# A change to a kernel

A Trainium2 kernel in raw Bass. Each change is traced through the code before it is run; then its result is given, and at the end why.

## The inputs

From the reference program:

~~~python
D_MODEL = 1024
BATCH = 1
SEQ = 256
DEPTH = 2
HEAD_DIM = 64
ROT_DIM = HEAD_DIM // 4
ROPE_THETA = 500000.0
NORM_EPS = 1e-6
NEG_INF = -1e30
MOBA_HEADS = 8
MOBA_BLOCK = 256
MOBA_TOPK = 3
MOBA_Q_CHUNK = 32
NSA_HEADS = 8
NSA_KV_HEADS = 2
NSA_GROUP = NSA_HEADS // NSA_KV_HEADS
NSA_CMP_LEN = 32
NSA_CMP_STRIDE = 16
NSA_CMP_HIDDEN = 256
NSA_SEL_BLOCK = 64
NSA_SEL_TOPK = 16
NSA_WINDOW = 512
NSA_Q_CHUNK = 32
NSA_FORCE = 1e4
DIFF_HEADS = 8
DIFF_QK_DIM = HEAD_DIM
DIFF_V_DIM = 2 * HEAD_DIM
DIFF_Q_CHUNK = 128
FFN_HIDDEN = -(-8 * D_MODEL // (3 * 256)) * 256
MOBA_W = MOBA_HEADS * HEAD_DIM
NSA_Q_W = NSA_HEADS * HEAD_DIM
NSA_KV_W = 3 * 2 * NSA_KV_HEADS * HEAD_DIM
NSA_GATE_W = 3 * NSA_HEADS
SPARSE_IN = 3 * MOBA_W + NSA_Q_W + NSA_KV_W + NSA_GATE_W
SPARSE_SPLITS = [MOBA_W, 2 * MOBA_W, 3 * MOBA_W, 3 * MOBA_W + NSA_Q_W, 3 * MOBA_W + NSA_Q_W + NSA_KV_W]
SPARSE_OUT = MOBA_W + NSA_Q_W
DIFF_OUT = DIFF_HEADS * DIFF_V_DIM
GRID_W = 64
CTX_LEN = 256
def setup_inputs(seed=0):
    out = dict(first_inputs(seed))
    for name, value in second_inputs(seed + 1).items():
        if name != "x":
            out[name + "_2"] = value
    return out
def setup_inputs(seed=0):
    import zlib
    import numpy as np
    out = dict(_drawn_inputs(seed))
    spreads = {}
    factors = {'attn_norm': 4.057,
     'moba_q_norm': 8.0,
     'moba_k_norm': 8.0,
     'nsa_q_norm': 8.0,
     'nsa_k_norm': 8.0,
     'nsa_cmp_pos': 7.296,
     'diff_q_norm': 8.0,
     'diff_k_norm': 8.0,
     'diff_out_norm': 5.885,
     'ctx_2': 4.216,
     'norm_g_2': 4.592,
     'pool_scale_2': 8.0,
     'attn_q_g_2': 28.529,
     'attn_k_g_2': 27.093,
     'final_g_2': 8.243}
    for name, (base, spread) in spreads.items():
        noise = np.random.default_rng([zlib.crc32(name.encode()), seed]).standard_normal(out[name].shape)
        drawn = base * np.exp(spread * noise) if base else spread * noise
        out[name] = __import__('jax').numpy.asarray(drawn.astype(out[name].dtype))
    for name, factor in factors.items():
        out[name] = (out[name] * factor).astype(out[name].dtype)
    return out
~~~

## The kernel

This version passes the check below. Parts that the changes do not touch are left out, as marked.

~~~python
from contextlib import ExitStack
import numpy as np
import concourse.bass as bass
from concourse import mybir
F32 = mybir.dt.float32
F32R = mybir.dt.float32r
BF16 = mybir.dt.bfloat16
I32 = mybir.dt.int32
ALU = mybir.AluOpType
ACT = mybir.ActivationFunctionType
AX = mybir.AxisListType.X
P = 128
D = 1024
S = 256
TT = S // P
KT = D // P
F1 = 2816
F2 = 4096
HD = 64
# ... lines 20 to 22 left out
EPS = 1e-6
# ... lines 24 to 78 left out
def build(nc, x, c, positions, ada_w, ada_b, attn_norm, ffn_norm, ffn_w_gate, ffn_w_up, ffn_w_down,
# ... lines 80 to 85 left out
    with stack:
        def sb(name, shape, dt=F32):
            return stack.enter_context(nc.sbuf_tensor(name, shape, dt))
        sems = {}
        def sem(name):
            if name not in sems:
                sems[name] = stack.enter_context(nc.semaphore(name))
            return sems[name]
        res = sb("res", [P, 2, TT, D])
        hT = sb("hT", [P, 2, KT, S], F32R)
        hT_hi, hT_lo = hT[:, 0], hT[:, 1]
# ... lines 97 to 102 left out
        ring = sb("ring", [P, 2, 2048])
        modrow = sb("modrow", [P, 6, 256])
# ... lines 105 to 111 left out
        modT = sb("modT", [P, 4, 2, 2, 2, KT])
        modA = sb("modA", [P, 4, 2, 2, KT])
# ... lines 114 to 122 left out
        mark = sb("mark", [P, 4])
        stat = sb("stat", [P, 64])
        rstat = sb("rstat", [P, 64])
# ... lines 126 to 131 stand in the diff
        rowmax = sb("rowmax", [P, 2, 4])
        coef = sb("coef", [P, 2, 4])
# ... lines 134 to 139 left out
        ps = stack.enter_context(nc.psum_tensor("ps", [P, 8, 512], F32))
# ... lines 141 to 150 left out
        TO_ROWS, TO_HIDDEN = (6, 0, 1, 3), (6, 3, 2, 4)
# ... lines 152 to 158 left out
        xn = wk(12288, 2048).rearrange("p (t n) -> p t n", t=TT)
        full = wk(14336, 2048).rearrange("p (k n) -> p k n", k=KT)
# ... lines 161 to 173 left out
        kvc = wk(0, 2048).rearrange("p (t n) -> p t n", t=TT)
# ... lines 175 to 181 left out
        def seg(name, kind, srcs, count, width=1024):
# ... lines 183 to 199 left out
        for s_ in range(2):
# ... lines 201 to 214 left out
        def unit_source(s_, i):
            kind = s_["kind"]
# ... lines 217 to 230 left out
        CMP_RAW = by_name["out0"]["base"]
# ... lines 232 to 242 left out
        for s_ in segs:
            if s_["kind"] in ("pair", "up"):
                tag = s_["name"][2:]
                hid_base[tag] = n_
                n_ += s_["count"] // 2 if s_["kind"] == "pair" else s_["count"]
        hid_done, hact_done, hid_sum = sem("hid_done"), sem("hact_done"), sem("hid_sum")
        sum_base, n_ = {}, 0
        for s_ in segs:
            if s_["kind"] in ("pair", "up"):
                sum_base[s_["name"][2:]] = n_
                n_ += s_["count"]
# ... lines 254 to 259 left out
        adab = [ada_b[0:1], ada_b[1:2], ada_b_2[0:1], ada_b_2[1:2]]
        w1c = nsa_cmp_w1[0].rearrange("s l d e -> s (l d) e").rearrange("s (k p) e -> s p k e", p=P)
        def ring_at(g, j):
# ... lines 263 to 272 stand in the diff
        ring_used = sem("ring_used")
        mod_rows, ada_turn, mod_ready, bias_landed = sem("mod_rows"), sem("ada_turn"), sem("mod_ready"), sem("bias_landed")
        x_full = [sem("x_full0"), sem("x_full1")]
# ... lines 276 to 283 stand in the diff
            last_use[slot] = r
        def ring_view(r):
            kind, n = ring_slot[r]
            if kind == "early":
                return wk((r - EARLY.start) * 2048, 2048)
            return wk(8192 + 2048 * n, 2048) if kind == "x" else ring[:, n, :]
        def ring_landed(r):
            kind, n = ring_slot[r]
            return {"early": early_full, "x": x_full, "ring": ring_full}[kind][n], 16 * slot_use[r]
        def ring_dma(eng, r):
# ... lines 294 to 300 left out
            at = v * D
            src = adaw[l][2 * b * P:(2 * b + 2) * P, :].rearrange("(k p) n -> p k n", p=P)[:, :, at:at + D]
# ... lines 303 to 316 left out
        NORMS = [(0, 0, 0), (0, 0, 1), (0, 1, 0), (0, 1, 1), (0, 2, 0), (0, 2, 1), (1, 2, 0), (1, 2, 1),
                 (1, 3, 0), (0, 3, 0), (0, 3, 1)]
        RESIDUALS_BEFORE = [0, 1, 2, 3, 4, 5, 6, 7, 8, 8, 9, 10]
        GATES = [(0, 0, 0), (0, 0, 1), (1, 0, 0), (1, 0, 1), (2, 0, 0), (2, 0, 1), (2, 1, 0), (2, 1, 1), (3, 0, 0), (3, 0, 1)]
# ... lines 321 to 323 left out
        T_BANKS = [TO_HIDDEN if n in (1, 3, 5, 7, 10) else TO_ROWS for n in range(len(NORMS))]
        PLAIN = (4, 6)
        def q_groups(stage):
# ... lines 327 to 341 left out
            k = [([src[:, t, h * P:(h + 1) * P] for src in (kvc, kvl) for t in range(TT)], kt3[:, h, :]) for h in range(4)]
# ... lines 343 to 345 left out
        def att(stage):
# ... lines 347 to 350 left out
            a.taken, a.mixed = sem(f"a{stage}_taken"), sem(f"a{stage}_mixed")
            a.steps = {0: 12, 1: 8, 3: 8}[stage]
# ... lines 353 to 359 stand in the diff
            if stage == 1:
                a.mix = wk(base, 2 * a.width).rearrange("p (b m n) -> p b m n", b=2, m=1)
                base += 2 * a.width
            a.pt = wk(base, 2 * a.maps * a.width).rearrange("p (b m n) -> p b m n", b=2, m=a.maps)
            a.scale = float(HD2 if stage == 3 else HD) ** -0.5
# ... lines 365 to 391 left out
        def _(sp):
# ... lines 393 to 403 left out
            sp.dma_start(res[:, 0, :, :], x[0].rearrange("(t p) n -> p t n", p=P)).then_inc(xl, 16)
# ... lines 405 to 416 left out
            def compression_dma(j):
                before = CMP_RAW + j - 4
                sp.wait_ge(lo_ready, 2 * (before + 1))
                slot = (CMP_RAW + j) % 4
                dst = wraw[:, slot, :].rearrange("p (k e) -> p k e", k=8)
                sp.dma_start(dst, w1c[j % 2][:, (j // 2) * 8:(j // 2 + 1) * 8, :]).then_inc(raw_full[slot], 16)
            sp.wait_ge(ring_used, 4)
            for s_ in segs:
# ... lines 425 to 442 left out
                for i in range(s_["count"]):
                    weight_dma(s_, i)
                    if s_["name"] == "up0" and i == 7:
                        sp.dma_start(res[:, 1, :, :], ctx_2[0].rearrange("(t p) n -> p t n", p=P)).then_inc(sem("ctx_landed"), 16)
            sp.dma_start(final_g, final_g_2.rearrange("(a n) -> a n", a=1).to_broadcast([P, D])).then_inc(sem("final_landed"), 16)
            for t in range(TT):
                for h in range(2):
                    cols = slice(512 * h, 512 * h + 512)
                    sp.wait_ge(sem("out_ready"), 2 * t + h + 1)
                    sp.dma_start(out[0, t * P:(t + 1) * P, cols], xn[:, t, cols]).then_inc(sem("stored"), 16)
            sp.wait_ge(sem("stored"), 32 * TT)
        @block.scalar
        def _(act):
# ... lines 456 to 462 left out
            def link(ins):
                chained[0] += 1
                ins.then_inc(chain, 1)
                act.wait_ge(chain, chained[0])
            def ring_fill(upto):
                while ring_next[0] < min(upto, RING_UNITS):
                    ring_dma(act, ring_next[0])
                    ring_next[0] += 1
            def ada_step(n=1):
                for _ in range(n):
                    g, j = STEP_PLAN[step_no[0]]
                    step_no[0] += 1
                    ring_fill(ring_at(g, j) + 3)
            def bias(l):
                for strm in range(2 if l >= 2 else 1):
# ... lines 478 to 485 stand in the diff
                if u >= 2:
                    act.wait_ge(unit_done, u - 1)
                if s_["kind"] == "down":
                    act.wait_ge(hid_done, hid_base[s_["name"][4:]] + i + 1)
                    at = 512 * i
                    nc.scalar.activation(act_hi[:, u % 2, :], hid[:, at:at + 512], ACT.Copy)
                w = unit_width(s_)
                for h in range(2):
                    part = slice(h * w // 2, (h + 1) * w // 2)
                    nc.scalar.activation(whi[:, u % 2, part], raw_view(u)[:, part], ACT.Copy).then_inc(hi_ready, 1)
# ... lines 496 to 499 left out
            def hidden_out(s_, i):
                u = s_["base"] + i
                tag = s_["name"][2:]
                if s_["kind"] == "pair":
# ... lines 504 to 515 left out
            def stream(name, hold_last=False):
                s_ = by_name[name]
                if s_["kind"] == "down":
                    act.wait_ge(hid_done, hid_base[name[4:]] + s_["count"])
                first, many, off = STREAM_PLAN.get(name, (0, 0, 0))
                fill_at, fill_to = BESIDE_FILL.get(name, (-1, 0))
                for i in range(s_["count"]):
                    if i < s_["count"] - 2:
                        split_unit(s_["base"] + i + 2)
                    if s_["kind"] != "down":
                        hidden_out(s_, i)
                    if i == s_["count"] - 2 or i == s_["count"] - 1 and not hold_last:
                        split_unit(s_["base"] + i + 2)
                    if 0 <= i - off < 4 * many:
# ... lines 530 to 535 stand in the diff
                act.wait_ge(dve_emptied, dve_count[panel + 1])
                for v, q in zip(views, squares_of(views, sq)):
                    nc.scalar.activation(q, v, ACT.Square).then_inc(head_squares, 1)
            def row_segment(name, hold_last=True, ada=False, heads=None, beside=None, own=False):
                s_ = by_name[name]
                for i in range(s_["count"]):
                    if ada:
                        ada_step()
                    if not (hold_last and i == s_["count"] - 1) and not (own and i >= s_["count"] - 2):
                        split_unit(s_["base"] + i + 2)
                    if i == 0 and heads is not None:
                        square_heads(*heads)
                    if beside is not None:
                        beside(i)
            def held_split(name):
                s_ = by_name[name]
                split_unit(s_["base"] + s_["count"] + 1)
            def panel_rows(rows, col, width):
                act.wait_ge(tile0_done, ROW_PANELS.index(panel_no[0]) + 1)
                for h in range(2):
                    w = min(512, width - 512 * h)
                    nc.scalar.activation(rows[:, 0, col + 512 * h:col + 512 * h + w], ps[:, D_BANKS[h], 0:w], ACT.Copy).then_inc(act_emptied, 1)
            def next_panel():
                panel_no[0] += 1
            def norm_rows():
                n = norm_no[0]
                norm_no[0] += 1
                strm = NORMS[n][0] if n < len(NORMS) else 0
# ... lines 564 to 567 left out
                junk = full.rearrange("p (q a) n -> p q (a n)", q=4)
                for t in range(TT):
                    for h in range(2):
                        if n > 0:
# ... lines 572 to 584 stand in the diff
                                                   bias=shift, scale=modA[:, l, strm, f, k:k + 1])
                    link(ins)
                    nc.scalar.activation(hT_hi[:, 2 * b:2 * b + 2, :], full[:, 2 * b:2 * b + 2, :], ACT.Copy).then_inc(sem("hT_hi_act"), 1)
# ... lines 588 to 592 left out
            def gate():
# ... lines 594 to 597 left out
                for h in range(2):
                    act.wait_ge(gate_psum, 2 * e + h + 1)
                    nc.scalar.activation(gate_b[:, 512 * h:512 * h + 512], ps[:, D_BANKS[h], :], ACT.Copy).then_inc(gate_copied, 1)
            def turns(stage, first=0, last=None):
                for g, (_, dst) in list(enumerate(q_groups(stage)))[first:last]:
                    if g % 2 == 0:
                        act.wait_ge(sem(f"turned{stage}"), g + 1)
                        d = dst if len(dst.shape) == 2 else dst.rearrange("p a b -> p (a b)")
                        nc.scalar.activation(d, ps[:, TURN_BANKS[g % 4], :], ACT.Copy).then_inc(sem(f"turn_act{stage}"), 1)
            def attention(stage, beside=None):
                a = ATT[stage]
                def exps(i):
# ... lines 610 to 615 left out
                    for m in range(2):
# ... lines 617 to 621 left out
                        for lo, hi, r in spans:
                            col = 4 * i + 2 * m + r if stage != 3 else 2 * i + m
                            bias = rowmax[:, i % 2, 2 * m + r:2 * m + r + 1] if stage != 3 else rowmax[:, i % 2, m:m + 1]
                            ins = nc.scalar.activation(a.p[:, i % 2, m, lo:hi], ps[:, bank, lo:hi], ACT.Exp, bias=bias,
                                                       scale=a.scale, accum_out=rowsum[:, col:col + 1])
                    ins.then_inc(a.exps, 1)
                def copy_pt(i):
# ... lines 629 to 637 left out
                    nc.scalar.activation(dst, src, ACT.Copy).then_inc(a.pT, 1)
# ... lines 639 to 647 left out
            def out_turn(stage):
                for b in range(4):
                    act.wait_ge(sem(f"out_turned{stage}"), b + 1)
                    nc.scalar.activation(hT_hi[:, 2 * b:2 * b + 2, :], ps[:, H_BANKS[b], :].rearrange("p (k n) -> p k n", k=2), ACT.Copy).then_inc(sem(f"out_hi{stage}"), 1)
# ... lines 652 to 677 left out
            def doubled_keys(i):
                if i == 1:
                    nc.scalar.activation(gsig[:, :, :], r0[:, :, 2816:2840], ACT.Exp, scale=-1.0).then_inc(sem("gsig_exp"), 1)
# ... lines 681 to 689 left out
            row_segment("in0_1", heads=(0, 0), beside=doubled_keys, ada=True, own=True)
# ... lines 691 to 702 left out
            def compression(i):
                if i == 4:
                    act.wait_ge(sem("cmp_shift"), 1)
                    nc.scalar.activation(cmp_s, cmp_s, ACT.Exp, scale=float(HD) ** -0.5).then_inc(sem("cmp_exp"), 1)
                if i in (8, 10):
# ... lines 708 to 714 stand in the diff
            held_split("out0")
            stream("up0")
            stream("down0", hold_last=True)
            next_panel()
            norm()
            held_split("down0")
            for n in range(3):
                row_segment(f"in1_{n}", heads=(1, n - 1) if n else None, beside=(lambda i: ring_fill(38) if i == 1 else None) if n == 0 else None)
                panel_rows(r1, 1024 * n, 1024)
                next_panel()
# ... lines 725 to 730 stand in the diff
            out_turn(1)
            def next_vector(i):
# ... lines 733 to 738 stand in the diff
            bias(2)
            held_split("out1")
            stream("up1")
            stream("down1", hold_last=True)
            next_panel()
            for s_ in range(2):
                act.wait_ge(unit_done, panel_end[9 if s_ == 0 else 11])
                act.dma_start(wk(0, 2048), pool_mats).then_inc(sem("pool_landed"), 16)
                act.dma_start(wk(2048, D), pool_scale_2[0:1].to_broadcast([P, D])).then_inc(sem("pool_landed"), 16)
# ... lines 748 to 787 stand in the diff
            stream("up3")
            stream("down3")
# ... lines 790 to 792 left out
        def _(dve):
            chained = [0]
            chain = sem("dve_chain")
# ... lines 796 to 799 left out
            def link(ins):
                chained[0] += 1
                ins.then_inc(chain, 1)
                dve.wait_ge(chain, chained[0])
            def vector_out(g):
# ... lines 805 to 813 stand in the diff
            def ada_step(n=1):
                for _ in range(n):
                    g, j = STEP_PLAN[step_no[0]]
                    step_no[0] += 1
                    if j == 3:
                        vector_out(g)
            def columns(l, f):
                dve.wait_ge(ada_turn, 2 * l + f + 1)
                for strm in range(2 if l >= 2 else 1):
                    src = ps[:, ADA_BANK, :].rearrange("p (w q j r) -> p w q j r", w=2, q=2, r=32)[:, :, :, :, strm]
                    for w in range(2):
                        dst = modT[:, l, strm, f, w, :].rearrange("p (j q) -> p q j", q=2)
                        ins = nc.vector.tensor_copy(dst, src[:, w])
                link(ins)
                g = 16 * f + 8 * l if l < 2 else 32 + (l - 2) * 16 + 8 * f
                for strm in range(2 if l >= 2 else 1):
                    ins = nc.vector.scalar_tensor_tensor(out=modA[:, l, strm, f, :], in0=modT[:, l, strm, f, 1, :], scalar=1.0,
                                                         in1=paramT[:, g:g + 8], op0=ALU.add, op1=ALU.mult)
                ins.then_inc(mod_ready, 1)
                dve.wait_ge(mod_ready, 2 * l + f + 1)
# ... lines 834 to 849 left out
            def hidden_out(s_, i):
# ... lines 851 to 863 left out
                nc.vector.tensor_reduce(dst.rearrange("p (f n) -> p f n", f=2), hidden_banks(i), AX, ALU.add).then_inc(hid_sum, 1)
# ... lines 865 to 868 left out
            def stream(name, hold_last=False, beside=None):
                s_ = by_name[name]
                first, many, off = STREAM_PLAN.get(name, (0, 0, 0))
                for i in range(s_["count"]):
                    if i < s_["count"] - 2:
                        split_unit(s_["base"] + i + 2)
                    hidden_out(s_, i)
                    if i == s_["count"] - 2 or i == s_["count"] - 1 and not hold_last:
                        split_unit(s_["base"] + i + 2)
                    if 0 <= i - off < 4 * many and (i - off) % 4 == 3:
                        vector_out(first + (i - off) // 4)
                    if beside is not None:
                        beside(i)
            def row_segment(name, hold_last=True, ada=False, heads=None, own=False):
                s_ = by_name[name]
                for i in range(s_["count"]):
                    if ada:
                        ada_step()
                    if not (hold_last and i == s_["count"] - 1) and not (own and i >= s_["count"] - 2):
                        split_unit(s_["base"] + i + 2)
                    if heads is not None:
                        heads(i)
# ... lines 891 to 899 left out
            def residual(strm):
# ... lines 901 to 913 left out
                for t in range(TT):
                    for h in range(2):
                        q, cols = 2 * t + h, slice(512 * h, 512 * h + 512)
# ... lines 917 to 920 left out
                        nc.vector.tensor_tensor(tmp[:, t, cols], ps[:, D_BANKS[q], :], gate_b[:, cols], ALU.mult).then_inc(dve_emptied, 1)
                        dve.wait_ge(dve_emptied, dve_count[n] + q + 1)
                        nc.vector.tensor_tensor(res[:, strm, t, cols], res[:, strm, t, cols], tmp[:, t, cols], ALU.add).then_inc(sem("res_ready"), 1)
                dve.wait_ge(sem("res_ready"), 4 * gate_no[0])
            def rsqrt(n):
                x, y, z = stat[:, 0:n], rstat[:, 0:n], nwt[:, 0:n]
                link(nc.vector.tensor_scalar(nwt_i[:, 0:n], stat[:, 0:n].bitcast(I32), 1, None, ALU.logical_shift_right))
                link(nc.vector.tensor_scalar(rstat[:, 0:n].bitcast(I32), nwt_i[:, 0:n], -1.0, float(0x5F3759DF), ALU.mult, ALU.add))
                nc.vector.tensor_scalar(x, x, -0.5, None, ALU.mult)
                for _ in range(3):
                    link(nc.vector.tensor_tensor(z, y, y, ALU.mult))
                    link(nc.vector.tensor_tensor(z, z, x, ALU.mult))
                    link(nc.vector.scalar_tensor_tensor(out=y, in0=z, scalar=1.5, in1=y, op0=ALU.add, op1=ALU.mult))
            def norm_rows():
                n = norm_no[0]
                norm_no[0] += 1
                strm = NORMS[n][0] if n < len(NORMS) else 0
                for t in range(TT):
                    dve.wait_ge(sem("squares"), 4 * n + 2 * t + 2)
# ... lines 940 to 951 stand in the diff
                if n in PLAIN:
                    s_ = (n - 4) // 2
# ... lines 954 to 957 left out
                def modulated(k):
                    src = ps[:, T_BANKS[n][k // 2], (k % 2) * S:(k % 2 + 1) * S]
                    if n in PLAIN:
                        return nc.vector.tensor_scalar(full[:, k, :], src, modA[:, l, strm, f, k:k + 1], None, ALU.mult)
                    return nc.vector.tensor_scalar(full[:, k, :], src, modA[:, l, strm, f, k:k + 1], modT[:, l, strm, f, 0, k:k + 1], ALU.mult, ALU.add)
                def low(ks):
                    nc.vector.tensor_tensor(hT_lo[:, ks, :], full[:, ks, :], hT_hi[:, ks, :].bitcast(F32), ALU.subtract).then_inc(sem("hT_ready"), 1)
# ... lines 965 to 971 stand in the diff
                dve.wait_ge(sem("xT_psum"), 4 * n + 3)
                modulated(4)
                link(modulated(5))
                link(nc.vector.tensor_copy(hT_hi[:, 4:6, :], full[:, 4:6, :]))
                low(slice(4, 6))
                dve.wait_ge(sem("hT_hi_act"), 2 * n + 2)
                low(slice(6, 8))
# ... lines 979 to 981 left out
            def head_norm(layer, h, parts):
# ... lines 983 to 986 left out
                def total(t):
                    return nc.vector.tensor_reduce(stat[:, t * nh:(t + 1) * nh], sq[t][:, 0:nh * width].rearrange("p (h d) -> p h d", h=nh), AX, ALU.add)
                def scaled(t):
                    r = rstat[:, t * nh:(t + 1) * nh].rearrange("p (a b c) -> p a b c", a=a, b=b).to_broadcast([P, a, b, width])
# ... lines 991 to 1027 left out
            def attention(stage, beside=None):
                a = ATT[stage]
                def maxima(i):
# ... lines 1031 to 1034 left out
                    if stage == 3:
                        link(nc.vector.tensor_reduce(rowmax[:, i % 2, 0:2], ps[:, b:b + 2, :], AX, ALU.max))
                        nc.vector.tensor_scalar(rowmax[:, i % 2, 0:2], rowmax[:, i % 2, 0:2], -a.scale, None, ALU.mult).then_inc(a.negmax, 1)
                    else:
# ... lines 1039 to 1041 left out
                        nc.vector.tensor_scalar(rowmax[:, i % 2, :], rowmax[:, i % 2, :], -a.scale, None, ALU.mult).then_inc(a.negmax, 1)
# ... lines 1043 to 1056 left out
                def take(i):
                    dve.wait_ge(a.pv, i + 1)
                    if stage == 0:
# ... lines 1060 to 1063 left out
                        cols = (0 if i < 4 else 512) + h * HD
# ... lines 1065 to 1095 left out
                    else:
                        cf = coef[:, i % 2, 0:2]
                        link(nc.vector.reciprocal(cf, rowsum[:, 2 * i:2 * i + 2]))
                        nc.vector.tensor_tensor(q3[:, :, i * P:(i + 1) * P], ps[:, 6, 0:256].rearrange("p (t d) -> p t d", t=TT),
                                                cf.rearrange("p (t c) -> p t c", c=1).to_broadcast([P, TT, P]), ALU.mult).then_inc(a.taken, 1)
                for i in range(a.steps + a.lag + 1):
# ... lines 1102 to 1107 left out
                    if i < a.ada:
                        ada_step()
                    if beside is not None:
                        beside(i)
                dve.wait_ge(a.taken, a.steps)
            def out_turn(stage):
                for b in range(4):
                    dve.wait_ge(sem(f"out_hi{stage}"), b + 1)
                    nc.vector.tensor_tensor(hT_lo[:, 2 * b:2 * b + 2, :], ps[:, H_BANKS[b], :].rearrange("p (k n) -> p k n", k=2),
# ... lines 1117 to 1122 stand in the diff
            nc.vector.memset(lam_s[:, :], 0.0).then_inc(sem("zeros_set"), 1)
            dve.wait_ge(sem("small_params"), 128)
            link(nc.vector.memset(half_r[:, :].bitcast(F32), 0.0))
# ... lines 1126 to 1153 left out
            nc.vector.memset(mark[:, 2:3], 0.0).then_inc(sem("angles"), 1)
# ... lines 1155 to 1177 left out
            nc.vector.memset(mark[:, 1:2], 0.0).then_inc(sem("key_heads0"), 1)
            row_segment("in0_1", ada=True, heads=lambda i: heads0(0, (i,)), own=True)
            nc.vector.memset(mark[:, 1:2], 0.0).then_inc(sem("moba_heads0"), 1)
# ... lines 1181 to 1202 left out
            nc.vector.memset(mark[:, 1:2], 0.0).then_inc(sem("query_heads0"), 1)
# ... lines 1204 to 1210 left out
            def compressed_rows(t):
                link(nc.vector.tensor_tensor(r0[:, t, 512:1024], r0[:, t, 512:1024], ps[:, LINK_BANK, :], ALU.add))
                nc.vector.memset(mark[:, 1:2], 0.0).then_inc(sem("cmp_taken"), 1)
# ... lines 1214 to 1282 left out
            nc.vector.tensor_reduce(lam_s[:, 0:2], lt, AX, ALU.add).then_inc(sem("lam_sum"), 1)
# ... lines 1284 to 1287 left out
            nc.vector.memset(mark[:, 1:2], 0.0).then_inc(sem("heads1"), 1)
# ... lines 1289 to 1293 left out
            rsqrt(n)
            for h in range(ATT[1].steps):
                for t in range(TT):
                    o = r1[:, t, h * P:(h + 1) * P]
                    ins = nc.vector.scalar_tensor_tensor(out=o, in0=o, scalar=rstat[:, TT * h + t:TT * h + t + 1], in1=gain_o[:, :], op0=ALU.mult, op1=ALU.mult)
# ... lines 1299 to 1301 left out
            def second_norm(i):
                if i == 0:
                    vector_out(11)
                if i == 2:
                    columns(1, 1)
            row_segment("out1", heads=second_norm)
# ... lines 1308 to 1310 left out
            stream("up1", beside=lambda i: vector_out(12) if i == 1 else None)
            columns(2, 0)
            stream("down1", hold_last=True, beside=lambda i: columns(2, 1) if i == 6 else None)
            residual(0)
# ... lines 1315 to 1332 stand in the diff
            acos = [const("ax_cos").rearrange("p (t a b d) -> p t a b d", t=TT, a=1, b=2)[:, t] for t in range(TT)]
            asin = [const("ax_sin").rearrange("p (t a b d) -> p t a b d", t=TT, a=1, b=2)[:, t] for t in range(TT)]
            rot3 = [wk(8192 + 2048 * t, 2048) for t in range(TT)]
            def heads3(n, parts):
                views = head_norm(3, n, parts)
                if n > 0 and 3 in parts:
                    nh = views[0].shape[2]
                    rows = q3 if n == 1 else kvl
# ... lines 1341 to 1348 stand in the diff
                    held_split(name)
# ... lines 1350 to 1356 stand in the diff
            columns(3, 1)
            out_turn(3)
            row_segment("out3")
            residual(0)
            norm()
            held_split("out3")
            stream("up3")
            stream("down3")
# ... lines 1365 to 1367 left out
            for t in range(TT):
                for h in range(2):
                    cols = slice(512 * h, 512 * h + 512)
                    nc.vector.scalar_tensor_tensor(out=xn[:, t, cols], in0=res[:, 0, t, cols], scalar=rstat[:, t:t + 1], in1=final_g[:, cols],
                                                   op0=ALU.mult, op1=ALU.mult).then_inc(sem("out_ready"), 1)
        @block.tensor
        def _(pe):
# ... lines 1375 to 1409 left out
            def columns(l, f, done):
                pe.wait_ge(mod_rows, done)
                bank7_wait()
                for w in range(2):
                    for q in range(2):
                        ins = nc.tensor.transpose(ps[:, ADA_BANK, (2 * w + q) * P:(2 * w + q + 1) * P], modrow[:, 3 * f + w, q * P:(q + 1) * P], ident)
                ins.then_inc(ada_turn, 1)
                bank7[0] = (mod_ready, 2 * l + f + 1)
# ... lines 1418 to 1436 left out
            def vector_units(g, first, last):
                for j in range(first, last):
                    vector_unit(g, j)
            def row_segment(name, ada=False, beside=None):
                s_ = by_name[name]
                n = panel_no[0]
                panel_no[0] += 1
                w = s_["width"]
                for i in range(4):
                    u = s_["base"] + i
                    if ada:
                        ada_step()
                    if beside is not None:
                        beside(i)
                    res_kind = PANEL_KIND[n] == "res"
                    for t, h, kk in BY_TILE if i == 0 or i == 3 and not res_kind else BY_QUARTER if i == 3 else BY_K:
                        k = 2 * i + kk
                        if t == 0 and h == 0:
                            fed_wait(k)
                            unit_wait(u, kk)
                        if k == 0 and h == 0:
                            emptied(n, t)
                        wd = min(512, w - 512 * h)
                        c0 = kk * w + 512 * h
                        ins = three(ps[:, D_BANKS[2 * t + h], 0:wd], hT_hi[:, k, t * P:(t + 1) * P], hT_lo[:, k, t * P:(t + 1) * P],
                                    whi[:, u % 2, c0:c0 + wd], wlo[:, u % 2, c0:c0 + wd], k == 0, k == KT - 1)
                        if k == KT - 1 and res_kind and (t, h) != (1, 1):
                            ins.then_inc(quarter_done, 1)
                        if k == KT - 1 and not res_kind and (t, h) == (0, 1):
                            ins.then_inc(tile0_done, 1)
                    ins.then_inc(unit_done, 1)
                fed[0] = None
# ... lines 1469 to 1493 left out
            def down_segment(name, beside=None):
# ... lines 1495 to 1500 left out
                pe.wait_ge(hid_sum, sum_base[tag] + by_name["up" + tag]["count"] - 1)
# ... lines 1502 to 1517 left out
                for i in range(s_["count"]):
# ... lines 1519 to 1521 left out
                    if beside is not None:
                        beside(i)
            def norm():
                n = norm_no[0]
                norm_no[0] += 1
                strm = NORMS[n][0]
                if n in PLAIN:
                    pe.wait_ge(sem("pool_landed"), 32 * (1 if n == 4 else 2))
                mats = wk(0, 2048).rearrange("p (g j n) -> p g j n", g=4, j=TT)
# ... lines 1531 to 1537 stand in the diff
                        for t in range(TT):
                            if n in PLAIN:
                                ins = mm(ps[:, T_BANKS[n][b], (k % 2) * S:(k % 2 + 1) * S], xn[:, t, k * P:(k + 1) * P], mats[:, b, t, :],
                                         start=(t == 0), stop=(t == TT - 1))
                            else:
                                ins = nc.tensor.transpose(ps[:, T_BANKS[n][b], (k % 2) * S + t * P:(k % 2) * S + (t + 1) * P], xn[:, t, k * P:(k + 1) * P], ident)
                    ins.then_inc(sem("xT_psum"), 1)
# ... lines 1545 to 1548 left out
            def gate():
                l, strm, f = GATES[gate_no[0]]
# ... lines 1551 to 1567 left out
                if pooled:
                    gate_out[0] = (sem("pool_gate"), 2 * strm + 2)
# ... lines 1570 to 1762 left out
            vector_units(8, 0, 4)
            norm()
            for n in range(3):
                row_segment(f"in1_{n}")
            vector_units(9, 0, 2)
# ... lines 1768 to 1773 left out
            vector_units(11, 2, 4)
            out_turn(1)
            row_segment("out1", beside=lambda i: columns(1, 1, 12) if i == 2 else None)
            vector_units(12, 0, 2)
            gate()
            vector_units(12, 2, 4)
            norm()
            up_segment("up1")
# ... lines 1782 to 1791 stand in the diff
                n = panel_no[0]
                panel_no[0] += 1
                unit_wait(u, 1)
                for t in range(TT):
                    emptied(n, t)
                    for g in range(4):
                        for kk in range(2):
# ... lines 1799 to 1801 left out
                            ins = three(ps[:, D_BANKS[2 * t + g // 2], (g % 2) * 256:(g % 2 + 1) * 256], hT_hi[:, k, t * P:(t + 1) * P], hT_lo[:, k, t * P:(t + 1) * P],
                                        whi[:, u % 2, k * 256:(k + 1) * 256], wlo[:, u % 2, k * 256:(k + 1) * 256], kk == 0, kk == 1)
# ... lines 1804 to 1827 stand in the diff
            turned(3)
            attention(3)
            columns(3, 1, 24)
            out_turn(3)
            row_segment("out3")
# ... lines 1833 to 1856 left out
~~~

## The check

Each version is built for the chip and then run in the instruction-level simulator with its race detector on. The run must end, and the outputs must be finite and agree with the reference within bounds. A version can fail by a data race, a semaphore race, a deadlock, NaN or inf, wrong values, a read of memory that it has not written, or a refusal by the build. The simulator fills memory that was never written with NaN and refuses most reads of bytes that still belong to an earlier tile.

## Change 1, to the kernel above

~~~diff
--- before.py
+++ after.py
@@ -126,6 +126,8 @@
         nwt = sb("nwt", [P, 64])
         nwt_i = sb("nwt_i", [P, 64], I32)
         sums = sb("sums", [P, 2, 2, TT])
+        eps_c = sb("eps_c", [P, 1])
+        root = sb("root", [P, 2, TT])
         zero16 = sb("zero16", [1, 512], BF16)
         hbuf = sb("hbuf", [P, 2, 512])
         rowsum = sb("rowsum", [P, 48])
@@ -263,10 +265,11 @@
             return 4 * g + j
         def ring_unit(r):
             return r // 4, r % 4
-        STEP_PLAN = [(g, j) for g in range(6) for j in range(4)] + [(9, 2), (9, 3)] + [(10, j) for j in range(4)] + [(11, 0), (11, 1)]
+        STEP_PLAN = [(g, j) for g in range(6) for j in range(4)] + [(9, 2), (9, 3)] + [(10, j) for j in range(4)] + [(11, 0), (11, 1)] \
+            + [(22, 2), (22, 3)] + [(23, j) for j in range(4)]
         STREAM_PLAN = {"up0": (6, 2, 0), "up1": (13, 3, 2), "down1": (16, 1, 0)}
-        BESIDE_FILL = {"down0": (2, 36), "down1": (5, 72), "up20": (2, 80), "up21": (2, 88), "up1": (0, 54)}
-        FOUR_SLOTS = (8, 12, 17, 18, 19, 20, 21, 22)
+        BESIDE_FILL = {"down0": (2, 36), "down1": (5, 72), "up20": (2, 78), "up21": (2, 84), "up1": (0, 54)}
+        WORK_SLOTS = {34: 0, 35: 1, 50: 0, 51: 1, 70: 0, 71: 1, 76: 0, 77: 1, 82: 0, 83: 1}
         EARLY = range(2, 8)
         ring_full = [sem("ring_full0"), sem("ring_full1")]
         early_full = {r: sem(f"early_full{r}") for r in EARLY}
@@ -276,8 +279,7 @@
         ring_slot, slot_use, slot_before = [], [], []
         last_use = {}
         for r in range(RING_UNITS):
-            g, j = r // 4, r % 4
-            slot = ("early", r) if r in EARLY else ("x", j - 2) if g in FOUR_SLOTS and j >= 2 else ("ring", r % 2)
+            slot = ("early", r) if r in EARLY else ("x", WORK_SLOTS[r]) if r in WORK_SLOTS else ("ring", r % 2)
             ring_slot.append(slot)
             slot_before.append(last_use.get(slot, -1))
             slot_use.append(sum(1 for s_ in ring_slot if s_ == slot))
@@ -353,7 +355,7 @@
             a.width = 512 if stage == 3 else 384
             a.maps = 1 if stage == 1 else 2
             a.lag = 2 if stage == 1 else 1
-            a.ada = {0: 0, 1: 8, 3: 0}[stage]
+            a.ada = {0: 0, 1: 8, 3: 6}[stage]
             base = {0: 12848, 1: 10240, 3: 10240}[stage]
             a.p = wk(base, 4 * a.width).rearrange("p (b m n) -> p b m n", b=2, m=2)
             base += 4 * a.width
@@ -478,8 +480,8 @@
                     act.dma_start(modrow[strm:P:32, :, :], adab[l].rearrange("a (v j n) -> (a j) v n", v=6, j=4)).then_inc(bias_landed, 16)
             def bias_last(slots):
                 for strm in range(2):
-                    for v in slots:
-                        act.dma_start(modrow[strm:P:32, v, :], adab[3][:, v * D:(v + 1) * D].rearrange("a (j n) -> (a j) n", j=4)).then_inc(bias_landed, 16)
+                    for v, w in slots:
+                        act.dma_start(modrow[strm:P:32, v:w, :], adab[3][:, v * D:w * D].rearrange("a (v j n) -> (a j) v n", v=w - v, j=4)).then_inc(bias_landed, 16)
             def split_weights(s_, i):
                 u = s_["base"] + i
                 act.wait_ge(*raw_landed(u))
@@ -530,6 +532,8 @@
                         ring_fill(ring_at(first, i - off) + 3)
                     if i == fill_at:
                         ring_fill(fill_to)
+                    if s_["kind"] == "down" and i == s_["count"] - 4:
+                        root_table()
             def square_heads(layer, n):
                 views, _, sq, _, panel = heads_of(layer, n)
                 act.wait_ge(act_emptied, act_count[panel + 1])
@@ -572,13 +576,29 @@
                             act.wait_ge(sem("res_ready"), 4 * RESIDUALS_BEFORE[n] - 3 + 2 * t + h)
                         nc.scalar.activation(junk[:, 2 * t + h, :], res[:, strm, t, 512 * h:512 * h + 512], ACT.Square, scale=1.0 / 32.0,
                                              accum_out=sums[:, n % 2, t, h:h + 1]).then_inc(sem("squares"), 1)
+                        act.wait_ge(sem("squares"), 4 * n + 2 * t + h + 1)
+                        if h == 0:
+                            link(nc.scalar.activation(root[:, 0, t:t + 1], sums[:, n % 2, t, 0:1], ACT.Identity, bias=eps_c[:, 0:1]))
+                        else:
+                            nc.scalar.activation(root[:, 1, t:t + 1], sums[:, n % 2, t, 1:2], ACT.Sqrt, bias=root[:, 0, t:t + 1]).then_inc(sem("rooted"), 1)
+                if n < len(NORMS):
+                    act.wait_ge(sem("root_inverse"), n + 1)
+                    for h in range(2):
+                        cols = slice(512 * h, 512 * h + 512)
+                        nc.scalar.activation(xn[:, 1, cols], res[:, strm, 1, cols], ACT.Copy, scale=rstat[:, 1:2]).then_inc(sem("xn_act"), 1)
+            def root_table():
+                nc.scalar.activation(mark[0:1, 2:3], mark[0:1, 3:4], ACT.Sqrt)
             def norm_columns():
                 n = norm_no[0] - 1
                 strm, l, f = NORMS[n]
+                act.wait_ge(mod_ready, 2 * l + f + 1)
+                act.wait_ge(sem("xT_psum"), 4 * n + 1)
+                for k in (0, 1):
+                    shift = 0.0 if n in PLAIN else modT[:, l, strm, f, 0, k:k + 1]
+                    nc.scalar.activation(hT_hi[:, k, :], ps[:, T_BANKS[n][0], k * S:(k + 1) * S], ACT.Identity,
+                                         bias=shift, scale=modA[:, l, strm, f, k:k + 1]).then_inc(sem("hT_first"), 1)
                 for b in (1, 3):
                     act.wait_ge(sem("xT_psum"), 4 * n + b + 1)
-                    if b == 1:
-                        act.wait_ge(mod_ready, 2 * l + f + 1)
                     for k in (2 * b, 2 * b + 1):
                         shift = 0.0 if n in PLAIN else modT[:, l, strm, f, 0, k:k + 1]
                         ins = nc.scalar.activation(full[:, k, :], ps[:, T_BANKS[n][b], (k % 2) * S:(k % 2 + 1) * S], ACT.Identity,
@@ -708,7 +728,7 @@
                     split_unit(by_name["out0"]["base"] + (i - 8) // 2)
             attention(0, beside=compression)
             out_turn(0)
-            row_segment("out0", ada=True)
+            row_segment("out0", ada=True, beside=lambda i: root_table() if i == 2 else None)
             next_panel()
             norm(spread_gate=True)
             bias(1)
@@ -725,6 +745,7 @@
                 held_split(f"in1_{n}")
             act.wait_ge(sem("lam_sum"), 1)
             nc.scalar.activation(lam_s[:, 2:4], lam_s[:, 0:2], ACT.Exp).then_inc(sem("lam_exp"), 1)
+            ring_fill(40)
             gate()
             turns(1)
             attention(1)
@@ -733,6 +754,8 @@
                 if i == 1:
                     act.wait_ge(ATT[1].taken, ATT[1].steps)
                     ring_fill(52)
+                if i == 2:
+                    root_table()
             row_segment("out1", beside=next_vector)
             next_panel()
             norm(spread_gate=True)
@@ -748,40 +771,40 @@
                 norm()
                 if s_ == 0:
                     held_split("down1")
-                    ring_fill(76)
-                    bias_last((0, 1, 3, 4))
+                    ring_fill(74)
+                    bias_last(((0, 2), (3, 5)))
                 else:
                     held_split("down20")
-                    ring_fill(84)
+                    ring_fill(80)
                 gate_no[0] += 1
                 next_panel()
                 norm(spread_gate=True)
                 split_unit(by_name[f"pool{s_}"]["base"] + 2)
                 if s_ == 1:
-                    bias_last((2, 5))
+                    bias_last(((2, 3), (5, 6)))
                 stream(f"up2{s_}")
                 stream(f"down2{s_}", hold_last=True)
                 next_panel()
             norm()
             held_split("down21")
-            row_segment("kvc", beside=lambda i: ring_fill(92) if i == 1 else None)
+            row_segment("kvc", beside=lambda i: ring_fill(86) if i == 1 else None)
             panel_rows(kvc, 0, 1024)
             next_panel()
             norm()
             held_split("kvc")
             for n, (name, rows) in enumerate((("q3", q3), ("kvl", kvl))):
-                row_segment(name, heads=(3, n), beside=(lambda i: ring_fill(94) if i == 1 else None) if n == 0 else None)
+                row_segment(name, heads=(3, n), beside=(lambda i: ring_fill(88) if i == 1 else None) if n == 0 else None)
                 panel_rows(rows, 0, 1024)
                 next_panel()
                 if name == "kvl":
                     square_heads(3, 2)
                 held_split(name)
-            ring_fill(96)
+            ring_fill(90)
             gate()
             turns(3)
             attention(3)
             out_turn(3)
-            row_segment("out3")
+            row_segment("out3", beside=lambda i: root_table() if i == 2 else None)
             next_panel()
             norm(spread_gate=True)
             held_split("out3")
@@ -805,9 +828,9 @@
                 l, v = g // 6, g % 6
                 dve.wait_ge(ring_used, ring_at(g, 3) + 1)
                 if v == 0:
-                    dve.wait_ge(bias_landed, (16, 32, 64, 192)[l])
+                    dve.wait_ge(bias_landed, (16, 32, 64, 128)[l])
                 if g == 20:
-                    dve.wait_ge(bias_landed, 256)
+                    dve.wait_ge(bias_landed, 192)
                 at = v * 256
                 m = modrow[:, :, :].rearrange("p v n -> p (v n)")[:, at:at + 256]
                 nc.vector.tensor_tensor(m, ps[:, ADA_BANK, 0:256], m, ALU.add).then_inc(mod_rows, 1)
@@ -940,12 +963,18 @@
                     a, b = sums[:, n % 2, t, 0:1], sums[:, n % 2, t, 1:2]
                     ins = nc.vector.scalar_tensor_tensor(out=stat[:, t:t + 1], in0=a, scalar=EPS, in1=b, op0=ALU.add, op1=ALU.add)
                 link(ins)
-                rsqrt(2)
+                x, y, z = stat[:, 0:TT], rstat[:, 0:TT], nwt[:, 0:TT]
+                nc.vector.tensor_scalar(x, x, -0.5, None, ALU.mult)
+                dve.wait_ge(sem("rooted"), TT * (n + 1))
+                link(nc.vector.reciprocal(y, root[:, 1, :]))
+                link(nc.vector.tensor_tensor(z, y, y, ALU.mult))
+                link(nc.vector.tensor_tensor(z, z, x, ALU.mult))
+                nc.vector.scalar_tensor_tensor(out=y, in0=z, scalar=1.5, in1=y, op0=ALU.add, op1=ALU.mult).then_inc(sem("root_inverse"), 1)
+                dve.wait_ge(sem("root_inverse"), n + 1)
                 if n < len(NORMS):
                     for h in range(2):
-                        for t in range(TT):
-                            cols = slice(512 * h, 512 * h + 512)
-                            nc.vector.tensor_scalar(xn[:, t, cols], res[:, strm, t, cols], rstat[:, t:t + 1], None, ALU.mult).then_inc(sem("xn_ready"), 1)
+                        cols = slice(512 * h, 512 * h + 512)
+                        nc.vector.tensor_scalar(xn[:, 0, cols], res[:, strm, 0, cols], rstat[:, 0:1], None, ALU.mult).then_inc(sem("xn_ready"), 1)
             def norm_columns():
                 n = norm_no[0] - 1
                 strm, l, f = NORMS[n]
@@ -965,7 +994,7 @@
                 dve.wait_ge(sem("xT_psum"), 4 * n + 1)
                 for k in (0, 1):
                     link(modulated(k))
-                    link(nc.vector.tensor_copy(hT_hi[:, k:k + 1, :], full[:, k:k + 1, :]))
+                    dve.wait_ge(sem("hT_first"), 2 * n + k + 1)
                     low(slice(k, k + 1))
                 dve.wait_ge(sem("hT_hi_act"), 2 * n + 1)
                 low(slice(2, 4))
@@ -1117,6 +1146,7 @@
                                             hT_hi[:, 2 * b:2 * b + 2, :].bitcast(F32), ALU.subtract).then_inc(sem(f"out_lo{stage}"), 1)
             nc.vector.memset(params[:, :], 0.0).then_inc(sem("params_zero"), 1)
             nc.vector.memset(zero16[:, :], 0.0).then_inc(hid_done, 2)
+            nc.vector.memset(eps_c[:, :], EPS)
             nc.vector.memset(mark[:, :], 0.0).then_inc(hact_done, 2)
             nc.vector.memset(cpad[:, :, :, :], 0.0)
             nc.vector.memset(modrow[:, :, :], 0.0).then_inc(sem("modrow_zero"), 1)
@@ -1315,18 +1345,18 @@
             for s_ in range(2):
                 norm()
                 held_split("down1" if s_ == 0 else "down20")
-                vector_out(17 if s_ == 0 else 19)
+                vector_out(17 if s_ == 0 else 18)
                 residual(s_)
                 norm()
                 split_unit(by_name[f"pool{s_}"]["base"] + 2)
-                stream(f"up2{s_}", beside=lambda i: vector_out(18 if s_ == 0 else 20) if i == 1 else None)
+                stream(f"up2{s_}", beside=lambda i: vector_out(19) if s_ == 1 and i == 1 else None)
                 if s_ == 1:
                     columns(3, 0)
                 stream(f"down2{s_}", hold_last=True)
                 residual(s_)
             norm()
             held_split("down21")
-            row_segment("kvc", heads=lambda i: vector_out(21) if i == 0 else None)
+            row_segment("kvc", heads=lambda i: vector_out(20) if i == 0 else None)
             panel_rows(kvc, 0, 1024)
             norm()
             held_split("kvc")
@@ -1341,8 +1371,6 @@
                     rv = [rows[:, t, 0:nh * P].rearrange("p (a b d) -> p a b d", a=nh, b=2) for t in range(TT)]
                     rotate(rv, acos, asin, [z[:, 0:nh * 256] for z in rot3], 32)
             for n, (name, rows) in enumerate((("q3", q3), ("kvl", kvl))):
-                if n == 0:
-                    vector_out(22)
                 row_segment(name, heads=lambda i: heads3(n, range(i, min(i + 1, 3))))
                 panel_rows(rows, 0, 1024)
                 if name == "q3":
@@ -1350,7 +1378,7 @@
                 heads3(n, (3,))
             heads3(2, range(4))
             nc.vector.memset(mark[:, 1:2], 0.0).then_inc(sem("heads3"), 1)
-            vector_out(23)
+            vector_out(21)
             held_split("kvl")
             turns(3)
             attention(3)
@@ -1531,7 +1559,8 @@
                 idle_products(IDLE_BANK, IDLE_NORM.get(n, 0))
                 for b in range(4):
                     if b % 2 == 0:
-                        pe.wait_ge(sem("xn_ready"), 4 * n + 2 + b)
+                        pe.wait_ge(sem("xn_ready"), 2 * n + 1 + b // 2)
+                        pe.wait_ge(sem("xn_act"), 2 * n + 1 + b // 2)
                     if b == 3 and T_BANKS[n] is TO_HIDDEN:
                         pe.wait_ge(*gate_out[0])
                     for k in (2 * b, 2 * b + 1):
@@ -1782,10 +1811,12 @@
             columns(2, 0, 16)
             down_segment("down1", beside=lambda i: columns(2, 1, 17) if i == 5 else None)
             for strm in range(2):
-                pooled_vector, hidden_vector = (17, 18) if strm == 0 else (19, 20)
-                vector_units(pooled_vector, 0, 4 if strm == 0 else 3)
+                if strm == 0:
+                    vector_units(17, 0, 4)
+                else:
+                    vector_units(18, 2, 4)
+                    vector_units(19, 0, 2)
                 gate()
-                vector_units(pooled_vector, 4 if strm == 0 else 3, 4)
                 norm()
                 s_ = by_name[f"pool{strm}"]
                 u = s_["base"]
@@ -1804,24 +1835,26 @@
                         if (t, g) in ((0, 1), (0, 3), (1, 1)):
                             ins.then_inc(quarter_done, 1)
                 ins.then_inc(unit_done, 1)
-                vector_units(hidden_vector, 0, 3)
+                if strm == 0:
+                    vector_units(18, 0, 2)
+                else:
+                    vector_units(19, 2, 4)
                 gate()
-                vector_units(hidden_vector, 3, 4)
                 norm()
                 up_segment(f"up2{strm}")
                 if strm == 1:
-                    columns(3, 0, 21)
+                    columns(3, 0, 20)
                 down_segment(f"down2{strm}")
-            vector_units(21, 0, 4)
+            vector_units(20, 0, 4)
             norm()
             row_segment("kvc")
-            vector_units(22, 0, 4)
+            vector_units(21, 0, 2)
             norm()
             row_segment("q3")
             row_segment("kvl")
-            vector_units(23, 0, 2)
+            vector_units(21, 2, 4)
             gate()
-            vector_units(23, 2, 4)
+            vector_units(22, 0, 2)
             idle_products(IDLE_BANK, IDLE_HEADS[3])
             pe.wait_ge(sem("heads3"), 1)
             turns(3)
~~~

### Trace

1. Hunks in order.
 - `eps_c` and `root` are new SBUF tensors, 4 and 16 bytes per partition.
 - `STEP_PLAN` gains (22,2), (22,3) and (23,0..3). `BESIDE_FILL` targets fall, and `WORK_SLOTS` replaces `FOUR_SLOTS`: units 76, 77 go to work slots; 74, 75, 78, 79, 86, 87, 90, 91 go to the ring.
 - `a.ada` for stage 3 becomes 6.
 - `bias_last` merges adjacent vectors into one DMA; the `bias_landed` totals become 128 and 192.
 - ScalarE gains `root_table` (on `mark`), a square root in `norm_rows`, half of `xn` (`xn_act`), and `hT_hi[:, 0:2]` (`hT_first`).
 - ScalarE's `ring_fill` targets move; `ring_fill(40)` is new.
 - VectorE replaces `rsqrt(2)` by a reciprocal and one Newton step (`rooted`, `root_inverse`), writes only `xn[:, 0]`, drops its copies into `hT_hi`, and memsets `eps_c`.
 - VectorE calls `vector_out` for 17 to 21 at new places.
 - TensorE waits on `xn_ready` and `xn_act`, and its `vector_units` for 17 to 22 move.

2. `eps_c` is written by `nc.vector.memset(eps_c[:, :], EPS)` without an increment. The signalled memsets of `mark` and `modrow` follow it on a strict FIFO engine. Which of them ScalarE waits on before its first norm is in left-out lines, so this rests there without a finding. `bias=eps_c[:, 0:1]` is a legal [P,1] operand.

3. Square root arithmetic. The Square accumulates (x/32)^2 over 512 columns, so the two sums add to the mean over 1024. `root[:, 0, t]` is sum0 + EPS and `root[:, 1, t]` is sqrt(sum1 + root0). VectorE forms x = -0.5·v, y = 1/root, then y·(1.5 + x·y²). That is the right Newton step. `squares` reaches 4n+2t+h+1 before each sum is read, `link` covers `root[:, 0, t]`, and `rooted` reaches 2(n+1). For n = 11 that is 24, which ScalarE also produces because its square roots stand outside `if n < len(NORMS)`. The values hold.

4. Could VectorE overwrite `rstat` while ScalarE scales `xn[:, 1]` with it? TensorE's b = 0 waits `xn_act` for 2n+1 and b = 2 for 2n+2. VectorE then waits `xT_psum` for 4n+1 and 4n+3 before leaving `norm_columns`. Reuse of `rstat` comes after both reads.

5. `xn_ready` now rises 2 per norm; TensorE asks 2n+1 at b = 0 and 2n+2 at b = 2. For n = 0 these are 1 and 2, for n = 10 they are 21 and 22. Counts agree.

6. `hT_first`: ScalarE reads `ps[:, T_BANKS[n][0], ...]` after `xT_psum` 4n+1, and VectorE's `modulated(k)` reads the same bank after the same wait. Does anything order `modulated(0)` against ScalarE's first read? No: VectorE waits for `hT_first` only after it. The Trainium skill's page on PSUM says two engines on one bank and quadrant collide, reads against reads included. Formerly ScalarE took positions 1 and 3 of `T_BANKS[n]` and VectorE positions 0 and 2. This is a real chip hazard in every norm. The bytes, however, are only read, so a detector that looks for conflicting writes has nothing to report; whether this one flags it is not shown.

7. `bias_last` counts. The earlier landed total for l = 2 is 64. The first call issues 2 streams × 2 DMAs, 64 more, giving 128. The second again adds 64, giving 192. Both constants match. `v:w` with `v=w - v` gives four partitions (rows strm, +32, +64, +96), w-v vectors, 256 columns. Shapes match.

8. Ring fills. Beside `down1` units up to 71 are filled; `ring_fill(74)` adds 72, 73. Beside `up20` the target 78 adds 74, 75 (ring) and 76, 77 (work slots). `ring_fill(80)` adds 78, 79, needing units 74, 75 consumed. `up21` to 84 adds 80, 81 and 82, 83. Then 86, 88 and 90 each add two. In attention 3 the steps ask up to 93 and on. Each ring slot is refilled after its previous unit in consumption order.

9. Order of vectors on TensorE. For strm 0: `vector_units(17, 0, 4)`, gate, norm 4, pool, `vector_units(18, 0, 2)`, gate, norm 5, `up20`, `down20`. For strm 1: `vector_units(18, 2, 4)`, `vector_units(19, 0, 2)`, gate, norm 6, pool, `vector_units(19, 2, 4)`, gate, norm 7. The norm numbers follow from `NORMS`: (0,2,0) is 4 and (1,2,0) is 6.

10. Order on VectorE. For s_ = 0: `norm()` (4), `held_split`, `vector_out(17)`, `residual`, `norm()` (5). For s_ = 1: `norm()` (6), `held_split("down20")`, `vector_out(18)`, `residual`. No earlier call of `vector_out(18)` remains: the former one beside `up20` at i == 1 is gone, and `STREAM_PLAN` has no entry for `up20` or `down20`.

11. Where does vector 19 accumulate? `vector_out` always reads `ps[:, ADA_BANK, 0:256]`, one region for every g. So unit (19, 0) must wait until `vector_out(18)` has emptied it. The body of `vector_unit` is left out, but `bank7_wait()` and `bank7[0] = (mod_ready, ...)` in `columns` show the protocol that guards this bank. Can that wait be met in strm 1? `vector_out(18)` stands behind VectorE's norm 6. Its `norm_columns` cannot get past `dve.wait_ge(sem("xT_psum"), 4 * n + 1)`, that is 25. After norm 5 the count is 24. The 25th increment comes from TensorE's norm 6, which stands behind `vector_units(19, 0, 2)` and the gate.

12. So TensorE waits at (19, 0) for `mod_rows` to reach 19, and VectorE cannot get past its wait for `xT_psum` 25. TensorE's queue does not carry a later transpose past the wait, and VectorE is strict FIFO. ScalarE cannot help: it waits for `xT_psum` in norm 6 as well. Before the change, `vector_units(19, 0, 3)` at this point needed only `vector_out(18)`, already done beside `up20`. Were no wait present, vector 19 would overwrite vector 18 instead.

13. The other moved units, for the same cycle. (18, 0) needs `vector_out(17)`, which follows norm 4 on VectorE, and TensorE has run norm 4 by then. (20, 0) needs `vector_out(19)` beside `up21`, already past. (21, 0) needs `vector_out(20)` at `kvc` i == 0, whose ring units precede it. (22, 0) needs `vector_out(21)` after `heads3`, which needs nothing behind (22, 0). Attention 3 finishes 22 and 23, giving `mod_rows` 24 for `columns(3, 1, 24)`. Only strm 1 closes a cycle.

14. Ranking. The unordered reads of one bank in step 6 come earlier in time but write nothing and may not be reported. The cycle of steps 11 and 12 holds on every schedule. The forecast is a stop at the second stream's pooled norm, with TensorE and VectorE waiting on each other; the lesser possibility is a bank conflict reported at the first norm.

Verdict before the run: it deadlocks (chance of passing: 7 in 100).

### Result

The version failed with a data race.

~~~text
PsumBankConflict: PSUM bank conflict (core 0): DVE READ(ps) and the earlier Activation READ(ps) both use PSUM bank 6, partitions 0-31, and nothing orders them: the earlier instruction is Activation instruction #29 and engine DVE is only synchronized with Activation instructions through #27.
Prior Instruction I-569 : ACT Activation out=[dt.float32r@hT_set+256:[[4096, 128], [1, 256]]] in=[dt.float32@ps_set+3328:[[4096, 128], [1, 256]], dt.float32@modT_set+1:[[256, 128], [1, 1]], dt.float32@modA_set+1:[[128, 128], [1, 1]], 0] func=ActivationFunctionType.Identity  update:S[hT_first]++1
Current Instruction I-2852 : DVE TensorScalarPtr wait:S[xT_psum]>=1 out=[dt.float32@work_set+14336:[[16384, 128], [1, 256]]] in=[dt.float32@ps_set+3072:[[4096, 128], [1, 256]], dt.float32@modA_set:[[128, 128], [1, 1]], dt.float32@modT_set:[[256, 128], [1, 1]]] op0=AluOpType.mult reverse0=False op1=AluOpType.add reverse1=False apply_transpose=False is_tensor_scalar_addr=False is_scalar_tensor_tensor=False is_tensor_tensor_scan=False negate_second_output=False  update:S[dve_chain]++1
~~~

## Trying a fix

Step 6 found this fault: ScalarE's new read of bank 6 at k = 1 (I-569) and VectorE's `modulated(0)` (I-2852) share only the wait `xT_psum` >= 1. VectorE must wait for both `hT_first` increments first. Steps 11 and 12 also hold, so `vector_out(18)` moves before norm 6.

~~~diff
--- before.py
+++ after.py
@@ -993,7 +993,7 @@
                     nc.vector.tensor_tensor(hT_lo[:, ks, :], full[:, ks, :], hT_hi[:, ks, :].bitcast(F32), ALU.subtract).then_inc(sem("hT_ready"), 1)
                 dve.wait_ge(sem("xT_psum"), 4 * n + 1)
+                dve.wait_ge(sem("hT_first"), 2 * n + 2)
                 for k in (0, 1):
                     link(modulated(k))
-                    dve.wait_ge(sem("hT_first"), 2 * n + k + 1)
                     low(slice(k, k + 1))
                 dve.wait_ge(sem("hT_hi_act"), 2 * n + 1)
@@ -1344,7 +1344,10 @@
             residual(0)
             for s_ in range(2):
+                if s_ == 1:
+                    vector_out(18)
                 norm()
                 held_split("down1" if s_ == 0 else "down20")
-                vector_out(17 if s_ == 0 else 18)
+                if s_ == 0:
+                    vector_out(17)
                 residual(s_)
                 norm()
~~~

With `hT_first` at 2n+2 both ScalarE reads of the bank are complete before VectorE touches it, and ScalarE needs nothing from VectorE between them, so no cycle arises. `vector_out(18)` needs `ring_used` 76, which TensorE reaches before its wait at (19, 0), and `bias_landed` 128, issued after norm 4. The risk is a later fault in the moved ring units or in `root_table`, hidden until now and partly resting on left-out lines; a pass is more likely than not. Chance of passing: 70 in 100.

The patched version passed the check.

The pass confirms that waiting for `hT_first` 2n+2 orders both engines' uses of the bank; the patched version was not run on a chip. It cures the fault, keeps ScalarE's new work and gives up the two engines' overlap on that bank. Moving `vector_out(18)` was never run alone: "Steps 11 and 12 also hold" rests on the left-out body of `vector_unit`, so that cycle is likely, not proven.

## Why change 1 failed

The deciding rule is the checker's: two engines that use one PSUM bank and the same partitions must be ordered, even when both only read. In the passing kernel ScalarE read positions 1 and 3 of the bank tuple and VectorE positions 0 and 2, so no bank of a norm had two readers.

The fault is also one that a chip could meet: the Trainium skill's page on PSUM states that overlapping reads by ScalarE and VectorE of one bank and quadrant raise `PSUM_COLLISION`, mostly with wrong data. How often these two reads would overlap on a chip was not measured.

The trace in hindsight. Step 6 found the two unordered readers and the rule for reads against reads, and left open whether this detector flags them. Step 14 then went wrong: it ranked the pair below the later stop because the two reads write nothing, and this checker reports two reads of one bank as well. The verdict of a deadlock fell with that ranking. Step 1 also counts vector 17 among the moved calls, but `vector_out(17)` and `vector_units(17, 0, 4)` keep their places. It also says that VectorE drops its copies into `hT_hi`, but only those for k = 0 and 1 go; the copy into `hT_hi[:, 4:6, :]` stays.

The cycle in steps 10 to 12 is likely real but was not shown, since the simulator stopped first in the failing version and the patched version no longer has that order: it calls `vector_out(18)` before `norm()` for `s_ == 1`. The wait inside `vector_unit` is not printed.

To carry over. When a change gives a second engine an access to a PSUM bank that another engine already uses in the same 32-partition quadrant, check that the two accesses themselves are ordered, since two reads also conflict. A wait placed after the second engine's access does not put the first engine's access before it.
